# A change to a kernel

A Trainium2 kernel in Tile. Each change is traced through the code before it is run; then its result is given, and at the end why.

## The inputs

From the reference program:

~~~python
D_MODEL = 1024
BATCH = 1
SEQ = 512
DEPTH = 2
CHUNK = 64
Q_BLOCK = 128
A_HEADS = 8
A_HEAD_DIM = 64
A_WIDTH = A_HEADS * A_HEAD_DIM
IDX_HEADS = 8
IDX_DIM = 64
TOPK_MAX = 256
B_HEADS = 8
B_Q_LORA = 384
B_KV_LORA = 256
B_NOPE = 64
B_ROPE = 32
B_QK = B_NOPE + B_ROPE
B_V = 64
B_WIDTH = B_HEADS * B_V
ROPE_BASE = 10000.0
REL_BUCKETS = 32
REL_MAX_DIST = 128
D_FF = 2816
CONV_W = 3
EPS = 1e-6
IN_SIZES = (A_WIDTH, A_WIDTH, A_WIDTH,
            IDX_HEADS * IDX_DIM, IDX_DIM, IDX_HEADS,
            B_Q_LORA, B_KV_LORA, B_ROPE,
            D_MODEL, D_MODEL)
IN_COLS = 3 * A_WIDTH + IDX_HEADS * IDX_DIM + IDX_DIM + IDX_HEADS + B_Q_LORA + B_KV_LORA + B_ROPE + 2 * D_MODEL
kernel_name = "hybrid_dsa_mla_convffn_chunk_causal"
_drawn_inputs = setup_inputs
def setup_inputs(seed: int = 0) -> dict:
    key = jax.random.key(seed)
    ks = jax.random.split(key, 22)
    f32 = jnp.float32
    L = DEPTH
    def lin(k, shape, fan_in):
        return jax.random.normal(k, shape, f32) * fan_in ** -0.5
    def gain(k, shape):
        return 1.0 + 0.02 * jax.random.normal(k, shape, f32)
    return {
        "x": jax.random.normal(ks[0], (BATCH, SEQ, D_MODEL), f32),
        "rel_bias": 0.1 * jax.random.normal(ks[1], (REL_BUCKETS, A_HEADS), f32),
        "norm_mix": gain(ks[2], (L, D_MODEL)),
        "w_in": lin(ks[3], (L, D_MODEL, IN_COLS), D_MODEL),
        "a_q_norm": gain(ks[4], (L, A_HEAD_DIM)),
        "a_k_norm": gain(ks[5], (L, A_HEAD_DIM)),
        "b_cq_norm": gain(ks[6], (L, B_Q_LORA)),
        "b_ckv_norm": gain(ks[7], (L, B_KV_LORA)),
        "b_w_uq": lin(ks[8], (L, B_Q_LORA, B_HEADS * B_QK), B_Q_LORA),
        "b_w_ukv": lin(ks[9], (L, B_KV_LORA, B_HEADS * (B_NOPE + B_V)), B_KV_LORA),
        "b_q_norm": gain(ks[10], (L, B_QK)),
        "b_k_norm": gain(ks[11], (L, B_QK)),
        "w_proj_a": lin(ks[12], (L, A_WIDTH, D_MODEL), A_WIDTH),
        "w_proj_b": lin(ks[13], (L, B_WIDTH, D_MODEL), B_WIDTH),
        "b_gate": 0.01 * jax.random.normal(ks[14], (L, 2 * D_MODEL), f32),
        "w_out": lin(ks[15], (L, D_MODEL, D_MODEL), D_MODEL),
        "norm_ffn": gain(ks[16], (L, D_MODEL)),
        "w_up": lin(ks[17], (L, D_MODEL, 2 * D_FF), D_MODEL),
        "conv_w": lin(ks[18], (L, CONV_W, 2 * D_FF), CONV_W),
        "conv_b": 0.01 * jax.random.normal(ks[19], (L, 2 * D_FF), f32),
        "w_down": lin(ks[20], (L, D_FF, D_MODEL), D_FF),
    }
def setup_inputs(seed=0):
    import zlib
    import numpy as np
    out = dict(_drawn_inputs(seed))
    spreads = {}
    factors = {'rel_bias': 4.607,
     'norm_mix': 3.214,
     'a_q_norm': 8.0,
     'a_k_norm': 8.0,
     'b_cq_norm': 8.0,
     'b_ckv_norm': 8.0,
     'b_q_norm': 8.0,
     'b_k_norm': 8.0,
     'b_gate': 8.0,
     'conv_b': 4.829}
    for name, (base, spread) in spreads.items():
        noise = np.random.default_rng([zlib.crc32(name.encode()), seed]).standard_normal(out[name].shape)
        drawn = base * np.exp(spread * noise) if base else spread * noise
        out[name] = __import__('jax').numpy.asarray(drawn.astype(out[name].dtype))
    for name, factor in factors.items():
        out[name] = (out[name] * factor).astype(out[name].dtype)
    return out
~~~

## The kernel

This version passes the check below. Parts that the changes do not touch are left out, as marked.

~~~python
import math
from contextlib import ExitStack
import numpy as np
import concourse.bass as bass
import concourse.tile as tile
from concourse import mybir
from concourse._compat import with_exitstack
F32 = mybir.dt.float32
F32R = mybir.dt.float32r
BF = mybir.dt.bfloat16
I32 = mybir.dt.int32
AF = mybir.ActivationFunctionType
OP = mybir.AluOpType
AX = mybir.AxisListType
S = 512
D = 1024
DEPTH = 2
D_FF = 2816
KD = D // 128
# ... lines 20 to 28 left out
O_QA, O_KA, O_VA, O_QI, O_KI, O_WI, O_CQ, O_CKV, O_KR, O_GA, O_GB = (
    0, 512, 1024, 1536, 2048, 2112, 2120, 2504, 2760, 2792, 3816)
V_MIX, V_FFN, V_AQ, V_AK, V_CQ, V_CKV, V_BQ, V_BK, V_GATE, V_CONV, V_CB, NV = (
    0, 8, 16, 17, 18, 21, 23, 24, 25, 41, 41 + 6 * NF, 41 + 8 * NF)
RATE_B = [0.85, 0.55, 0.75, 0.55]
RATE_A = [0.95, 1.05, 0.65, 0.95]
RATE_T = 0.2
LAG_S = 22
LAG_T = 4
GAP_B = 12
# ... lines 39 to 47 stand in the diff
TWO = 1
F_RAW = 5
LAG_C = 2
LAG_U = 3
SELPE = 0
UPT = 'DT'
PRE = 1
PBO = 0
VL = 0
TAIL = 1
# ... lines 58 to 63 left out
LO = 'dv'
# ... lines 65 to 68 left out
GA_0 = 0
GBL = 0
LAG_D = [2, 4, 5, 7, 8, 10, 12]
WPOOL = []
WMOD = 1
NEWT = 1
WB = [4, 4, 3]
N_SLOTS = 65
FS = 10
DNV = 1
# ... lines 79 to 85 stand in the diff
GAP_A = 12
BB = 'L'
LAG_N = 16
PSUM = {'D': 2, 'L': 3, 'T': 2, 'Y': 1}
FF_PARTS = ((0, 10), (10, 22))
DOWNS = {0: ((1, True, True), (2, True, True), (3, True, True), (0, True, False)), 10: ((0, False, True), (1, True, True), (2, True, True), (3, True, True))}
UPL = [9]
def dense_plan():
    p = [("qi", m, 1024) for m in range(4)] + [("kiw", 0, 1024)]
    p += [("ckv", j, 1024) for j in range(2)] + [("cq", j, 1024) for j in range(3)]
# ... lines 96 to 108 left out
    for f0, f1 in FF_PARTS:
        for f in range(f0, f1):
            p += [("uv", f, 1024), ("ug", f, 1024)]
        p += [("dn", 11 * mp + kp, 512) for mp, _, _ in DOWNS[f0] for kp in range(f0 // 2, f1 // 2)]
    return p
PLAN = dense_plan()
PLAN_SIZE = sum(128 * n for _, _, n in PLAN)
W_COLS = max(n for _, _, n in PLAN)
class Weights:
    def __init__(self, nc, wd, pool, slot, later):
        self.nc, self.wd, self.pool, self.slot, self.later = nc, wd, pool, slot, later
        self.seq = []
        off = 0
        for l in range(DEPTH):
            for name, idx, n in PLAN:
                self.seq.append((name, idx, n, off))
# ... lines 125 to 131 stand in the diff
    def load(self, i):
        if i >= len(self.seq) or i in self.raw:
            return
        n = self.seq[i][2]
        t = self.pool.tile([128, W_COLS], F32, name=f"wr{i}", tag="wr", bufs=WB[0])
        self.nc.sync.dma_start(t[:, :n], self.source(i, 0, n))
        self.raw[i] = t
    def split(self, i, lag=0):
        if i >= len(self.seq) or i in self.parts:
            return
        n = self.seq[i][2]
        self.load(i)
        t = self.raw[i]
        h = self.pool.tile([128, W_COLS], F32R, name=f"wh{i}", tag="wh", bufs=WB[1])
        o = self.pool.tile([128, W_COLS], F32R, name=f"wl{i}", tag="wl", bufs=WB[1])
        name = self.seq[i][0]
        self.parts[i] = (h, o)
        self.raw[i] = None
        if name == "dn":
            self.split_four(i, t, h, o, lag)
            return
        ins = self.nc.scalar.copy(h[:, :n], t[:, :n])
        if self.pin:
            self.pin(ins)
        if name in DL and not any(self.seq[j][0] == "dn" for j in (i - 1, i - 2)):
            self.low_by_dma(t[:, :n], o[:, :n])
            return
        eng, step = (self.nc.gpsimd, PCH) if name in WPOOL else (self.nc.vector, n)
        def low():
            for a in range(0, n, step):
                c = slice(a, min(n, a + step))
                eng.tensor_tensor(out=o[:, c], in0=t[:, c], in1=h[:, c].bitcast(F32), op=OP.subtract)
        self.later(lag, low)
    def split_four(self, i, t, h, o, lag):
        self.sums(i, t)
        self.nc.scalar.copy(h[:, :896], t[:, 128:1024])
        kp = self.seq[i][1] % 11
# ... lines 169 to 171 left out
        self.later(lag, lambda: self.nc.vector.tensor_tensor(
            out=o[:, :896], in0=t[:, 128:1024], in1=h[:, :896].bitcast(F32), op=OP.subtract))
    def low_by_dma(self, t, o):
        self.nc.scalar.activation(o, t, AF.Copy, scale=-1.0)
        self.nc.gpsimd.dma_start(o.bitcast(F32), t, accum_op=OP.add)
    def sums(self, i, t):
        if t in self.summed:
            return
        self.summed.append(t)
        su = SU2 if self.seq[i][1] % 11 >= FS // 2 else SUMS
        if self.seq[i - WB[1]][0] != "dn":
# ... lines 183 to 185 left out
        g(0)(out=b[:, 4], in0=b[:, 1], in1=b[:, 0], op=OP.subtract)
        g(1)(out=b[:, 5], in0=b[:, 4], in1=b[:, 3], op=OP.subtract)
        g(2)(out=b[:, 6:8], in0=b[:, 0:3:2], in1=b[:, 3:6:2], op=OP.add)
    def get(self, name, idx):
        i = self.at
        assert self.seq[i][:2] == (name, idx), (self.seq[i], name, idx)
        self.at += 1
        self.split(i)
        return self.parts.pop(i)
    def ahead(self):
        for j in range(1, WB[1]):
            self.split(self.at + j, 2)
        for j in range(WB[1], WB[1] + WB[0] - 1):
            self.load(self.at + j)
        if PRE and self.at + WB[1] < len(self.seq) and self.seq[self.at + WB[1]][0] == "dn":
            self.sums(self.at + WB[1], self.raw[self.at + WB[1]])
@with_exitstack
def trunk(ctx: ExitStack, tc: tile.TileContext, xT, wd, vecs, rel, rot_n, onehot, outT):
    nc = tc.nc
    cst = ctx.enter_context(tc.tile_pool(name="cst", bufs=1))
    sb = ctx.enter_context(tc.tile_pool(name="sb", bufs=1))
    ps = ctx.enter_context(tc.tile_pool(name="ps", bufs=1, space=bass.MemoryType.PSUM))
    dr = ctx.enter_context(tc.tile_pool(name="dr", bufs=1, space=bass.MemoryType.DRAM))
    uid = [0]
    def nm(s):
        uid[0] += 1
        return f"{s}_{uid[0]}"
    def slot(s, dt=F32):
        return sb.tile([128, 512], dt, name=nm(s), tag="slot", bufs=N_SLOTS)
    def small(s, shape, dt=F32):
        n = int(np.prod(shape))
        assert n <= 16
        t = sb.tile([128, 16], dt, name=nm(s), tag="small", bufs=48)
# ... lines 219 to 221 left out
    def small_rot():
        t = sb.tile([128, 2, 4, 16], F32, name=nm("rot"), tag="rot", bufs=2)
        return t[:, 0], t[:, 1]
    N_PS = PSUM
    def bank(tag):
        return ps.tile([128, 512], F32, name=nm(tag), tag=tag, bufs=N_PS[tag])
    mm = nc.tensor.matmul
    V, A, G = nc.vector, nc.scalar, nc.gpsimd
    clock = [0]
    pending = []
    def later(n, f):
        if n == 0:
            f()
        else:
            pending.append((clock[0] + n, f))
    def tick(n=1):
        clock[0] += n
        while True:
            ready = next((x for x in pending if x[0] <= clock[0]), None)
            if ready is None:
# ... lines 242 to 244 left out
    def flush():
        while pending:
            pending.pop(0)[1]()
    def hi_lo(src, name, scale=None, lag=1):
        h, o = slot(name + "h", F32R), slot(name + "l", F32R)
        split_into(h, o, src, scale, lag)
        return h, o
    def split_into(h, o, src, scale=None, lag=1):
        if scale is None:
            A.copy(h, src)
            later(lag, lambda: V.tensor_tensor(out=o, in0=src, in1=h.bitcast(F32), op=OP.subtract))
        else:
            A.activation(h, src, AF.Copy, scale=scale)
            later(lag, lambda: V.scalar_tensor_tensor(o, src, scale, h.bitcast(F32), op0=OP.mult, op1=OP.subtract))
    def stack(p, name, t0=0):
        e, o = slot(name + "e", F32R), slot(name + "o", F32R)
        c = slice(t0, 512)
        A.copy(e[0:64, c], p[0:64, c])
        A.copy(o[64:128, c], p[64:128, c])
        def low():
            V.tensor_tensor(out=e[64:128, c], in0=p[0:64, c], in1=e[0:64, c].bitcast(F32), op=OP.subtract)
            V.tensor_tensor(out=o[0:64, c], in0=p[64:128, c], in1=o[64:128, c].bitcast(F32), op=OP.subtract)
        later(1, low)
# ... lines 268 to 275 left out
    def rsqrt(a, shape, quick=False):
        y, t = small("y", shape), small("t", shape)
        V.tensor_scalar(y.bitcast(I32), a.bitcast(I32), -0.5, float(0x5F3759DF), op0=OP.mult, op1=OP.add)
        if not (quick or NEWT):
            for _ in range(3):
# ... lines 281 to 285 left out
        for _ in range(3):
# ... lines 287 to 293 left out
    no_sync = mybir.DependencyInfo(mybir.DependencyClass.NoSync, mybir.DependencyReason.DATA)
    tables = {"now": None, "last": [], "these": []}
    def table(func, out, in_, **kw):
        i = A.activation(out, in_, func, **kw)
        if func != tables["now"]:
            tables.update(now=func, last=tables["these"], these=[])
        for j in tables["last"]:
            tc.add_manual_dep(i.ins, j.ins.name, no_sync, reason="tables change seldom")
        tables["these"].append(i)
        return i
# ... lines 304 to 310 stand in the diff
    warm_bank = bank("T")
    def keep_warm(n, cols):
        for _ in range(n):
            tc.keep_in_program_order(mm(warm_bank[:, :cols], lhsT=warm[:, 0:128], rhs=warm[:, :cols], start=True,
# ... lines 315 to 332 stand in the diff
    G.memset(ident, 1.0)
    G.affine_select(out=ident, in_=ident, pattern=[[1, 128]], compare_op=OP.is_equal, fill=0.0, base=0,
                    channel_multiplier=-1)
    ident_b = cst.tile([128, 128], BF, name="identb")
    G.tensor_copy(ident_b, ident)
    ones = cst.tile([128, 2], F32, name="ones")
    G.memset(ones, 1.0)
    late_q = cst.tile([128, 4, 4], F32, name="lateq")
    late_k = cst.tile([128, 4, 4], F32, name="latek")
    G.memset(late_q, 0.0)
    G.memset(late_k, 0.0)
    for t in range(4):
        G.memset(late_q[0:64, t, t:t + 1], BIG)
        G.memset(late_k[64:128, t, t:t + 1], 1.0)
# ... lines 347 to 353 stand in the diff
    gab = cst.tile([128, 2 * DEPTH], F32, name="gab")
    bias_dram = dr.tile([8, 640], F32, name="biasd")
# ... lines 356 to 368 stand in the diff
            mm(p[0:8, 0:w], lhsT=relb, rhs=oh[n][0:32, 0:w], start=True, stop=True)
            A.copy(tb[n][0:8, 0:w], p[0:8, 0:w])
            nc.scalar.dma_start(bias_dram[:, n * 512:n * 512 + w], tb[n][0:8, 0:w])
        src, dst = bias_dram[:], skew_dram[:]
        nc.scalar.dma_start(bass.AP(tensor=dst.tensor, offset=dst.offset, ap=[[5120, 128], [640, 8], [1, 640]]),
                            bass.AP(tensor=src.tensor, offset=src.offset, ap=[[0, 128], [640, 8], [1, 640]]))
        for l in range(DEPTH):
            for i, q, k, n in ((0, V_AQ, V_AK, 64), (1, V_BQ, V_BK, 96)):
                c = gab[:, 2 * l + i:2 * l + i + 1]
                G.tensor_tensor(out=c, in0=vc(l, q), in1=vc(l, k), op=OP.mult)
                G.tensor_scalar(c, c, n ** -0.5, None, op0=OP.mult)
    class Norm:
        def __init__(self, gain):
            self.gain = gain
            self.h, self.o = [None] * KD, [None] * KD
            self.acc = None
            self.waiting = []
        def parts(self, k, x, lag):
            self.h[k], self.o[k] = hi_lo(x, "hx", self.gain[:, k:k + 1], lag)
        def square(self, k, x, lag):
            q = slot("sq")
            A.activation(q, x, AF.Square)
            if k == 0:
                self.acc = q
            else:
                later(lag, lambda: V.tensor_tensor(out=self.acc, in0=self.acc, in1=q, op=OP.add))
        def finish(self, gap):
            p = bank("T")
# ... lines 397 to 400 left out
            self.epsv = cst.tile([128, 4], F32, name=nm("epsv"))
            self.rstd = cst.tile([128, 4], F32, name=nm("rstd"))
# ... lines 403 to 412 left out
            later(gap, rest)
        def rescale(self, xs, lag, step):
            h2, o2 = [None] * KD, [None] * KD
            self.scaled = h2, o2
            def one(k):
                t = slot("xr")
                V.tensor_tensor(out=t, in0=xs[k], in1=self.row, op=OP.mult)
                h2[k], o2[k] = hi_lo(t, "hr", self.gain[:, k:k + 1], 1)
            for k in range(KD):
                later(lag + step * k, lambda k=k: one(k))
        def after(self, f):
            if self.waiting is None:
                f()
            else:
                self.waiting.append(f)
        @staticmethod
        def spread(col, row):
            p = bank("T")
            for i in range(4):
                nc.tensor.transpose(p[:, i * 128:(i + 1) * 128], col[:, i:i + 1].to_broadcast([128, 128]), ident)
            A.copy(row, p)
    def dense(kt, parts, xh, xl, evac, c0=0, last=True, tag="D", t0=0):
        h, o = parts
        p = bank(tag)
        c = lambda k: slice(c0 + k * 128, c0 + (k + 1) * 128)
        if "d" in LO:
            seq = [(h[:, c(k)], x[k]) for k in range(kt) for x in (xh, xl)] + [(o[:, c(k)], xh[k]) for k in range(kt)]
        else:
            seq = [q for k in range(kt) for q in ((h[:, c(k)], xh[k]), (h[:, c(k)], xl[k]), (o[:, c(k)], xh[k]))]
        for n, (w, x) in enumerate(seq):
            if n and n % 3 == 0:
                yield
            mm(p[:, t0:], lhsT=w, rhs=x[:, t0:], start=n == 0, stop=n == len(seq) - 1, skip_group_check=True)
        if last:
            W.ahead()
        evac(p)
        yield
    def rows(name, grp, nrm, evac):
        pp = [bank("D").rearrange("p (t c) -> p t c", t=2) for _ in range(2)]
        for half in range(2):
            h, o = W.get(name, 2 * grp + half)
            for b in range(2):
                for t in range(2):
                    ts = slice((2 * b + t) * 128, (2 * b + t + 1) * 128)
                    c = lambda k: slice(k * 256, (k + 1) * 256)
                    xs = [(nrm.h[4 * half + k][:, ts], nrm.o[4 * half + k][:, ts]) for k in range(4)]
                    if "r" in LO:
                        seq = [(x, h[:, c(k)]) for k in range(4) for x in xs[k]] + [(xs[k][0], o[:, c(k)])
                                                                                for k in range(4)]
                    else:
                        seq = [q for k in range(4) for q in ((xs[k][0], h[:, c(k)]), (xs[k][1], h[:, c(k)]),
                                                             (xs[k][0], o[:, c(k)]))]
                    for n, (x, w) in enumerate(seq):
                        mm(pp[b][:, t, :], lhsT=x, rhs=w, start=n == 0 and half == 0 and t == 0,
# ... lines 467 to 469 left out
                if b == 1:
                    W.ahead()
                if half:
                    evac(b, pp[b])
# ... lines 474 to 477 left out
    def mix_dense(l, nrm):
        st["qi"] = [None] * 8
        st["gb"], st["ga"] = [None] * 8, [None] * 8
        def evac_qi(m, p):
            st["qi"][2 * m:2 * m + 2] = stack(p, "qi", T_IDX)
        def evac_kiw(p):
            wk = slot("wk")
            A.copy(wk[64:104], p[64:104])
            t = slot("ki")
            V.tensor_tensor(out=t[0:64], in0=p[0:64], in1=nrm.row[0:64], op=OP.mult)
            h, o = slot("kih", F32R), slot("kil", F32R)
            A.copy(h[0:64], t[0:64])
            A.copy(h[64:128], t[0:64])
            def low():
                V.tensor_tensor(out=o[0:64], in0=t[0:64], in1=h[0:64].bitcast(F32), op=OP.subtract)
                V.tensor_copy(o[64:128], o[0:64].bitcast(F32))
            later(2, low)
            st["kih"], st["kil"] = h, o
            later(3, lambda: turn_wk(wk))
        def turn_wk(wk):
            p = bank("T")
# ... lines 499 to 502 left out
            A.copy(wn[:, 0:160], p[:, 0:160])
# ... lines 504 to 509 left out
            V.scalar_tensor_tensor(r2, nrm.rstd, IDX_SCALE, nrm.rstd, op0=OP.mult, op1=OP.mult)
# ... lines 511 to 516 left out
            cos = rotn[:, 0:64].rearrange("p (t c) -> p t c", c=16)
            sin = rotn[:, 64:128].rearrange("p (t c) -> p t c", c=16)
# ... lines 519 to 526 left out
            G.tensor_tensor(out=k3[:, :, 0:16], in0=k3[:, :, 0:16], in1=t3[:, :, 0:16], op=OP.subtract)
            G.tensor_tensor(out=k3[:, :, 16:32], in0=k3[:, :, 16:32], in1=t3[:, :, 16:32], op=OP.add)
            G.tensor_tensor(out=k3, in0=k3, in1=nrm.rstd[:, :, None].to_broadcast([128, 4, 32]), op=OP.mult)
            G.tensor_tensor(out=t3, in0=k3, in1=k3, op=OP.mult)
            ss = cst.tile([128, 4], F32, name=nm("sskr"))
            later(6, lambda: V.tensor_reduce(out=ss, in_=t3, axis=AX.X, op=OP.add))
            st["kr"], st["sskr"] = k3, ss
        raw, sqs = [], []
        def sums(sq, n):
            p = bank("T")
# ... lines 537 to 539 left out
            m = cst.tile([128, 4], F32, name=nm("ms"))
            V.scalar_tensor_tensor(m, p[:, 0:4], 1.0 / n, nrm.epsv, op0=OP.mult, op1=OP.add)
            return m
        def evac_ckv(j, p):
            r, q = slot("ckr"), slot("sqc")
            A.activation(r, p, AF.Copy, scale=vc(l, V_CKV + j))
            A.activation(q, p, AF.Square)
            raw.append(r)
            sqs.append(q)
            if j == 1:
                G.tensor_tensor(out=sqs[0], in0=sqs[0], in1=q, op=OP.add)
                later(LAG_N, ckv_norm)
        def ckv_norm():
            f = rsqrt(sums(sqs, 256), [4])
            row = slot("crow")
            def apply():
                Norm.spread(f, row)
                st["ckvh"], st["ckvl"] = [], []
                later(2, scale)
            def scale():
                for r in raw:
                    V.tensor_tensor(out=r, in0=r, in1=row, op=OP.mult)
                    h, o = hi_lo(r, "ckv")
                    st["ckvh"].append(h)
                    st["ckvl"].append(o)
            later(LAG_N, apply)
        st["cqh"], st["cql"] = [], []
        sqq = []
        def evac_cq(j, p):
            q = slot("sqq")
            A.activation(q, p, AF.Square)
            sqq.append(q)
            if j:
                G.tensor_tensor(out=sqq[0], in0=sqq[0], in1=q, op=OP.add)
            h, o = hi_lo(p, "cq", vc(l, V_CQ + j))
            st["cqh"].append(h)
            st["cql"].append(o)
            if j == 2:
                def f():
                    m = sums(sqq, 384)
                    V.tensor_scalar(m, m, EPS, None, op0=OP.mult)
                    st["epscq"] = m
                later(LAG_N, f)
        def evac_gate(name, m, p):
            g = slot(name)
            if name == "gb" and GBL and not PBO:
                A.copy(g, p)
                late.append((g, nrm.row))
# ... lines 588 to 601 stand in the diff
                i, part, x = q
                ins = mm(pp[i][:, T_IDX:], lhsT=w[i][part], rhs=x, start=k == 0 and x is xh and part == 0,
# ... lines 604 to 629 stand in the diff
        for j in range(2):
            yield from dense(KD, W.get("ckv", j), nrm.h, nrm.o, lambda p, j=j: evac_ckv(j, p))
        for j in range(3):
            yield from dense(KD, W.get("cq", j), nrm.h, nrm.o, lambda p, j=j: evac_cq(j, p))
        done.add("latent")
        def heads(name, grp, gain):
            ss = small("ss", [16])
            nat = []
            def evac(b, p):
                p = p.rearrange("p t c -> p (t c)")
                r, q = slot("raw"), slot("sqa")
                A.copy(r, p)
                A.activation(q, p, AF.Square)
                later(2, lambda: V.tensor_reduce(out=ss[:, 8 * b:8 * b + 8],
                                                 in_=q.rearrange("p (a d) -> p a d", d=64), axis=AX.X, op=OP.add))
                nat.append(r)
                if b == 1:
                    later(2, norm)
            def norm():
                m = small("m", [16])
                V.scalar_tensor_tensor(m.rearrange("p (t h) -> p t h", h=4), ss.rearrange("p (t h) -> p t h", h=4),
                                       1.0 / 64, nrm.epsv[:, :, None].to_broadcast([128, 4, 4]), op0=OP.mult,
                                       op1=OP.add)
                f = rsqrt(m, [16])
                def scale():
# ... lines 655 to 658 left out
                later(LAG_S, scale)
                for pr in range(2):
                    later(LAG_S + LAG_T + 3 * pr, lambda pr=pr: turn(pr))
            def turn(pr):
                p = bank("T")
                for t in range(4):
                    c = (t % 2) * 256 + pr * 128
                    pin(nc.tensor.transpose(p[:, t * 128:(t + 1) * 128], nat[t // 2][:, c:c + 128], ident), t, "A")
                hd = 4 * grp + 2 * pr
                if gain is None:
                    st["qa"][hd:hd + 2] = stack(p, name)
                    return
                for i, (r, r2) in enumerate(((slice(0, 64), slice(64, 128)), (slice(64, 128), slice(0, 64)))):
                    t, low = slot("kah", F32R), slot("kal", F32R)
                    A.activation(t[r], p[r], AF.Copy, scale=gain[r])
                    nc.sync.dma_start(t[r2].bitcast(F32), t[r].bitcast(F32))
                    def rest(t=t, low=low, r=r, r2=r2):
                        V.scalar_tensor_tensor(low[r], p[r], gain[r], t[r].bitcast(F32), op0=OP.mult,
                                               op1=OP.subtract)
                        nc.sync.dma_start(low[r2].bitcast(F32), low[r].bitcast(F32))
                    later(1, rest)
                    st["ka"][hd + i] = t, low
            yield from rows(name, grp, nrm, evac)
        st["qa"], st["ka"] = [None] * 8, [None] * 8
        st["va"] = [[None] * 2 for _ in range(4)]
        def evac_va(grp, b, p):
            for t in range(2):
# ... lines 686 to 688 left out
                split_into(d[:, :, 0:64], d[:, :, 64:128], p[:, t, :].rearrange("p (h c) -> p h c", c=64),
                           nrm.rstd[:, j:j + 1])
        def attn_a(grp):
            yield from heads("qa", grp, None)
            yield from heads("ka", grp, gab[:, 2 * l:2 * l + 1])
            yield from rows("va", grp, nrm, lambda b, p: evac_va(grp, b, p))
            done.add(f"a{grp}")
        cos = rotn[:, 0:64].rearrange("p (t c) -> p t c", c=16)
        sin = rotn[:, 64:128].rearrange("p (t c) -> p t c", c=16)
        def attn_b(g):
            kn, qn = [slot("kn") for _ in range(4)], [slot("qn") for _ in range(4)]
            by_head = lambda x: x[:, 0:400].rearrange("p (h c) -> p h c", c=100)
            k4, q4 = [by_head(x) for x in kn], [by_head(x) for x in qn]
            vb = [slot("vb", F32R) for _ in range(4)]
            ssk, ssq = small("ssk", [4, 4]), small("ssq", [4, 4])
            def squares(p4, ss, n):
                q = slot("sqb")
                q4_ = q[:, 0:4 * n].rearrange("p (h c) -> p h c", c=n)
                A.activation(q4_, p4, AF.Square)
                later(2, lambda: V.tensor_reduce(out=ss, in_=q4_, axis=AX.X, op=OP.add))
            while len(st.get("ckvl", ())) < 2:
                yield
            h, o = W.get("kv", g)
            for t in range(4):
                ts = slice(t * 128, (t + 1) * 128)
                p = bank(BB)
                xs = [(st["ckvh"][k][:, ts], st["ckvl"][k][:, ts]) for k in range(2)]
                seq = ([(x, h, k) for k in range(2) for x in xs[k]] + [(xs[k][0], o, k) for k in range(2)] if "k" in LO
                       else [q for k in range(2) for q in ((xs[k][0], h, k), (xs[k][1], h, k), (xs[k][0], o, k))])
                for n, (x, w, k) in enumerate(seq):
# ... lines 719 to 721 left out
                if t == 3:
                    W.ahead()
                p = p.rearrange("p (h c) -> p h c", c=64)
                A.copy(k4[t][:, :, 0:64], p[:, 0:4])
# ... lines 726 to 729 left out
            def keys():
# ... lines 731 to 734 left out
                def scale():
# ... lines 736 to 742 left out
                later(LAG_S, scale)
            later(3, keys)
            tiles = [W.get("uq", 2 * g + i) for i in range(2)]
            for t in range(4):
                ts = slice(t * 128, (t + 1) * 128)
                p = bank(BB)
                xs = [(st["cqh"][k][:, ts], st["cql"][k][:, ts]) for k in range(3)]
                seq = [(x, 0, k) for k in range(3) for x in xs[k]] + [(xs[k][0], 1, k) for k in range(3)]
# ... lines 751 to 773 left out
            def queries():
# ... lines 775 to 778 left out
                def scale():
# ... lines 780 to 834 left out
    class Feeder:
# ... lines 836 to 839 left out
        def at(self, h):
# ... lines 841 to 852 left out
        for _ in gen:
# ... lines 854 to 874 left out
        for _ in range(TOPK // 8):
# ... lines 876 to 892 left out
    def softmax_end(h, P, sums, hd):
        r = small("rs", [4])
        V.reciprocal(r, sums)
        for i in range(4):
            w = 128 * (i + 1)
            c = slice(P0[i], P0[i] + w)
            if i in NORM_ACT:
                A.activation(P[:, c], P[:, c], AF.Copy, scale=r[:, i:i + 1])
            else:
                V.tensor_scalar(P[:, c], P[:, c], r[:, i:i + 1], None, op0=OP.mult)
    def values(P, v, half, two):
        y = bank("Y")
        parts = {}
        def turn(j):
            p = bank("T")
# ... lines 908 to 916 left out
        def rest(n):
            for _ in range(n):
# ... lines 919 to 930 left out
        A.copy(two["low"][r], y[64:128])
        V.tensor_tensor(out=two["sum"][r], in0=y[0:64], in1=two["low"][r], op=OP.add)
        if half:
            A.copy(two["yh"], two["sum"])
            (G if "Y" in POOL else V).tensor_tensor(out=two["yl"], in0=two["sum"], in1=two["yh"].bitcast(F32),
                                                    op=OP.subtract)
        yield
    def bias_a(h):
        P = sb.tile([128, 1280], F32, name=nm("P"), tag="P", bufs=WB[2])
        M = slot("M")
        a = skew_dram[:]
        nc.sync.dma_start(M, bass.AP(tensor=a.tensor, offset=a.offset + 640 * h + 127, ap=[[5119, 128], [1, 512]]))
# ... lines 943 to 949 left out
    def scores_a(h, P):
# ... lines 951 to 955 left out
        for i in range(4):
            w = 128 * (i + 1)
            p = bank("L")
# ... lines 959 to 964 left out
            V.tensor_tensor_reduce(out=c, in0=p[:, :w], in1=M[:, 512 - w:512] if SELPE else c, op0=OP.add, op1=OP.min, scale=-1.0,
                                   scalar=3e38, accum_out=mx[:, i:i + 1])
            table(AF.Exp, c, c, scale=-1.0, bias=mx[:, i:i + 1], accum_out=sums[:, i:i + 1])
# ... lines 968 to 970 left out
    def turn_b(h):
# ... lines 972 to 974 left out
        for x, gain in ((qn, None), (kn, gab[0:100, 2 * st["l"] + 1:2 * st["l"] + 2])):
            p = bank("T")
# ... lines 977 to 983 left out
    def scores_b(h, P):
# ... lines 985 to 987 left out
        for i in range(4):
            w = 128 * (i + 1)
            p = bank("L")
# ... lines 991 to 999 left out
    def weave(gens, each, others=()):
        live = [g for g in gens if g is not None]
        while live:
            for g in list(live):
                try:
                    next(g)
                except StopIteration:
                    live.remove(g)
                    continue
                tick()
                each()
    def steps(gen, n):
        for _ in range(n):
            if next(gen, None) is None:
                return
    def chain(*gens):
        for g in gens:
            if g is not None:
                yield from g
# ... lines 1019 to 1033 stand in the diff
        fl = Filler(mix_dense(l, nrm))
        if l:
            for k in range(SQ_DOWN, KD):
# ... lines 1037 to 1043 stand in the diff
        tk = top_k()
        def side_tk(n):
            for _ in range(n):
                try:
                    next(tk)
                except StopIteration:
                    return
        due = [0.0]
        def side_0():
            due[0] += RATE_0
# ... lines 1054 to 1058 left out
        def mixer(name, scores, turn, v, each, group):
            st[name + "h"] = [slot(name + "h", F32R) for _ in range(4)]
            st[name + "l"] = [slot(name + "l", F32R) for _ in range(4)]
# ... lines 1062 to 1065 left out
            for h in range(8):
# ... lines 1067 to 1069 left out
                each.at(h)
                if turn:
                    P = sb.tile([128, 1280], F32, name=nm("P"), tag="P", bufs=WB[2])
# ... lines 1073 to 1077 left out
                prev = values(P[0] if type(P) is tuple else P, v(h), h % 2, two)
            return prev
        st["l"] = l
        for _ in range(GAP_B):
# ... lines 1082 to 1093 left out
        for _ in range(GAP_A):
# ... lines 1095 to 1112 left out
        xs = [slot("x") for _ in range(KD)]
        for k in range(KD):
            nc.sync.dma_start(xs[k], xT[k * 128:(k + 1) * 128, :] if l == 0 else x_dram[:, k * 512:(k + 1) * 512])
        flush()
        mh, ml = [None] * 8, [None] * 8
        def evac_pa(m, p):
# ... lines 1119 to 1123 left out
            mh[m], ml[m] = hi_lo(g, "mg")
        for m2 in range(4):
            parts = W.get("pa", m2)
            for m in range(2):
                run(dense(4, parts, yah, yal, lambda p, m=2 * m2 + m: evac_pa(m, p), c0=512 * m, last=m == 1))
        nrm = Norm(vc(l, V_FFN, KD))
        def evac_out(m, p):
            V.tensor_tensor(out=xs[m], in0=p, in1=xs[m], op=OP.add)
            nrm.parts(m, xs[m], 1)
            nrm.square(m, xs[m], 1)
        for m in range(8):
            run(dense(KD, W.get("wo", m), mh, ml, lambda p, m=m: evac_out(m, p)))
        later(4, lambda nrm=nrm: nrm.finish(8))
        act = {}
        left = {}
        def act_pair(kp, c0, c1):
            a, b = slice(0, 256), slice(256, 512)
            t, t2 = slot("t"), slot("t2")
            (G if "0" in ACTP else V).tensor_tensor(out=t[:, a], in0=c0[:, b], in1=c0[:, a], op=OP.subtract)
            (G if "1" in ACTP else V).tensor_tensor(out=t2[:, a], in0=c1[:, b], in1=c0[:, b], op=OP.subtract)
            (G if "2" in ACTP else V).tensor_tensor(out=t[:, b], in0=c1[:, b], in1=t[:, a], op=OP.subtract)
            (G if "3" in ACTP else V).tensor_tensor(out=t2[:, b], in0=c1[:, a], in1=t[:, b], op=OP.subtract)
            d = act[kp] = {}
            if kp % 2 == 0 or not left:
                left["at"] = slot("b11h", F32R), slot("b11l", F32R), a
            else:
                left["at"] = left["at"][:2] + (b,)
            h, o, c = left["at"]
            split_into(h[:, c], o[:, c], c0[:, a], lag=2)
            d["b11"] = h[:, c], o[:, c]
            for n1, n2, src in (("b21", "b22", c1), ("t1", "t2", t), ("t3", "n4", t2)):
                h, o = hi_lo(src, n1, lag=2)
                d[n1], d[n2] = (h[:, a], o[:, a]), (h[:, b], o[:, b])
        def conv(p, f, then, raw):
# ... lines 1158 to 1160 left out
            if raw:
                u = slot("u")
                V.tensor_tensor(out=u, in0=p, in1=nrm.row, op=OP.mult)
# ... lines 1164 to 1194 left out
        def down(mp, pairs, first, last, then):
# ... lines 1196 to 1198 left out
            for kp in pairs[:-TAIL_3] if final else pairs:
                h, o = W.get("dn", 11 * mp + kp)
                begin, end = first and kp == pairs[0], last and kp == pairs[-1]
                seq = []
# ... lines 1203 to 1281 left out
        for f0, f1 in FF_PARTS:
            act.clear()
            left.clear()
            for f in range(f0, f1):
                raw = f < F_RAW
                xh, xo = (nrm.h, nrm.o) if raw else nrm.scaled
# ... lines 1288 to 1307 left out
        nrm = nxt
# ... lines 1309 to 1314 left out
def constants():
# ... lines 1316 to 1318 left out
    rot_n = np.concatenate([np.ascontiguousarray(t.reshape(4, 128, 16).transpose(1, 0, 2)).reshape(128, 64)
                            for t in (cos, sin)], axis=1)
    onehot = np.zeros((32, 640), np.float32)
# ... lines 1322 to 1324 left out
def lay_out(i):
# ... lines 1326 to 1357 left out
    wd = np.empty(DEPTH * PLAN_SIZE, np.float32)
    at = 0
# ... lines 1360 to 1363 left out
    vecs = np.empty((128, DEPTH * NV), np.float32)
# ... lines 1365 to 1369 left out
        for at, n in ((V_AQ, "a_q_norm"), (V_AK, "a_k_norm")):
# ... lines 1371 to 1373 left out
        for at, n in ((V_BQ, "b_q_norm"), (V_BK, "b_k_norm")):
# ... lines 1375 to 1379 left out
    rot_n, onehot = constants()
# ... lines 1381 to 1384 left out
def kernel(**inputs):
# ... lines 1386 to 1389 left out
    for name, a in lay_out(inputs).items():
        arrays[f"in_{name}_dram"] = a
        args.append(nc.dram_tensor(f"in_{name}_dram", a.shape, mybir.dt.from_np(a.dtype), kind="ExternalInput").ap())
    args.append(nc.dram_tensor("out_0_dram", (D, S), F32, kind="ExternalOutput").ap())
# ... lines 1394 to 1398 left out
~~~

## The check

Each version is built for the chip and then run in the instruction-level simulator with its race detector on. The run must end, and the outputs must be finite and agree with the reference within bounds. A version can fail by a data race, a semaphore race, a deadlock, NaN or inf, wrong values, a read of memory that it has not written, or a refusal by the build. The simulator fills memory that was never written with NaN and refuses most reads of bytes that still belong to an earlier tile. Tile gives a tile its slot at its first write; tiles of one tag take their slots in the order in which the code first writes them, while other ready work may be reordered; a deadlock over slots is found when the kernel is built.

## Change 1, to the kernel above

~~~diff
--- before.py
+++ after.py
@@ -39,9 +39,10 @@
 NORM_ACT = [3]
 E_V = [2, 1, 2, 2, 2, 0]
 PT = 0
-WARM = 12
-W0_AT = (0, 3)
-LAG_F = 29
+WARM = 7
+FIRST = 3
+W_PAIR = 2
+LAG_F = 22
 POOL = ''
 SUMS = '2'
 ACTP = '0'
@@ -79,7 +80,7 @@
 LAG_X = 4
 LAG_G = 29
 PINS = 'FS'
-LAG_Q = 4
+SQ_AT = 4
 GB_0 = 4
 GB_1 = 4
 GAP_I = 4
@@ -125,7 +126,7 @@
                 off += 128 * n
         self.raw, self.parts, self.summed = {}, {}, []
         self.pin = None
-        self.at = 2
+        self.at = FIRST
     def source(self, i, lo, hi):
         _, _, n, off = self.seq[i]
         return bass.AP(tensor=self.wd.tensor, offset=self.wd.offset + off + lo, ap=[[n, 128], [1, hi - lo]])
@@ -304,7 +305,6 @@
     W = Weights(nc, wd, sb, slot, later)
     vec = cst.tile([128, DEPTH * NV], F32, name="vec")
     x0 = [slot("x") for _ in range(KD)]
-    w0 = [[], []]
     warm = sb.tile([128, 512], BF, name="warm", tag="slot", bufs=N_SLOTS)
     V.memset(warm, 0.0)
     A.activation(small("first", [2]), warm[:, 0:2], AF.Square)
@@ -315,18 +315,26 @@
                                         stop=True))
     keep_warm(WARM, 512)
     gain0 = cst.tile([128, KD], F32, name="gain0")
-    for k in range(KD):
-        nc.sync.dma_start(x0[k], xT[k * 128:(k + 1) * 128, :])
-        if k == 0:
-            nc.sync.dma_start(gain0, vecs[:, V_MIX:V_MIX + KD])
-        if k in W0_AT:
-            for i in range(2):
-                t = slot("w")
-                c = 512 * W0_AT.index(k)
-                nc.sync.dma_start(t, W.source(i, c, c + 512))
-                w0[i].append(t)
-    W.load(2)
-    nc.sync.dma_start(vec, vecs)
+    rotn = cst.tile([128, 128], F32, name="rotn")
+    relb = cst.tile([32, 8], F32, name="relb")
+    oh = [slot("oh"), slot("oh")]
+    first_w = [slot("w") for _ in range(FIRST)]
+    pair_w = [None]
+    nc.scalar.dma_start(gain0, vecs[:, V_MIX:V_MIX + KD])
+    with tc.manual_schedule(engines={mybir.EngineType.SP}):
+        for k in range(KD):
+            nc.sync.dma_start(x0[k], xT[k * 128:(k + 1) * 128, :])
+            if k == 0:
+                for i in range(FIRST):
+                    nc.sync.dma_start(first_w[i][:, :256], W.source(i, 0, 256))
+            elif k % 2 and k < KD - 1:
+                t = sb.tile([128, W_COLS], F32, name=nm("wr"), tag="wr", bufs=WB[0])
+                src = bass.AP(tensor=wd.tensor, offset=wd.offset + 128 * (k + 1),
+                              ap=[[1024, 128], [128 * 1024, FIRST], [1, 256]])
+                nc.sync.dma_start(t[:, :256 * FIRST].rearrange("p (i c) -> p i c", c=256), src)
+                pair_w.append(t)
+        W.load(FIRST)
+        nc.sync.dma_start(vec, vecs)
     def vc(l, i, n=1):
         return vec[:, l * NV + i:l * NV + i + n]
     ident = cst.tile([128, 128], F32, name="ident")
@@ -347,7 +355,6 @@
     edge = cst.tile([128, 512], F32, name="edge")
     G.memset(edge, 0.0)
     G.memset(edge[0:64, 448:512], OUTSIDE)
-    rotn = cst.tile([128, 128], F32, name="rotn")
     sel = cst.tile([128, 1280], BF, name="sel")
     G.memset(sel[:, 0:128], 0.0)
     G.memset(sel[0:64, 64:128], BIG)
@@ -356,13 +363,7 @@
     skew_dram = dr.tile([128, 8 * 640], F32, name="skewd")
     x_dram = dr.tile([128, KD * 512], F32, name="xd")
     SEL0 = [0, 128, 384, 768]
-    oh = [slot("oh"), slot("oh")]
-    G.dma_start(oh[0][0:32], onehot[:, 0:512])
-    G.dma_start(oh[1][0:32, 0:128], onehot[:, 512:640])
     def late_consts():
-        nc.scalar.dma_start(rotn, rot_n)
-        relb = cst.tile([32, 8], F32, name="relb")
-        nc.scalar.dma_start(relb, rel)
         tb = [slot("tb"), slot("tb")]
         for n, w in ((0, 512), (1, 128)):
             p = bank("T")
@@ -588,14 +589,23 @@
             else:
                 tables["v"] = V.tensor_tensor(out=g, in0=p, in1=nrm.row, op=OP.mult)
             st[name][m] = g
-        def first_block(k, pp):
-            w = [[x[:, k % 4 * 128:k % 4 * 128 + 128] for x in w0[i][k // 4]] for i in range(2)]
+        n_first = 2 if l else FIRST
+        pp = [bank("L") for _ in range(n_first)]
+        if l:
+            ww = [W.get("qi", i) for i in range(2)]
+        while nrm.o[-1] is None:
+            yield
+        def first_block(k):
             xh, xl = nrm.h[k][:, T_IDX:], nrm.o[k][:, T_IDX:]
+            a = k % 2 * 128
+            w = [[x[:, a:a + 128] for x in first_w[i]] if k < 2 else
+                 [x[:, 256 * i + a:256 * i + a + 128] for x in pair_w[k // 2]] for i in range(FIRST)]
             if k == 0:
-                seq = ((0, 0, xh), (0, 0, xl), 3, (0, 1, xh), 6, (1, 0, xh), (1, 0, xl), 3, (1, 1, xh))
+                seq = ((0, 0, xh), 2, (1, 0, xh), 2, (2, 0, xh), 2, (0, 0, xl), (1, 0, xl), (2, 0, xl), (0, 1, xh), 1,
+                       (1, 1, xh), 2, (2, 1, xh))
             else:
-                seq = ((0, 0, xh), (0, 1, xh), (1, 0, xh), (1, 1, xh), (0, 0, xl), (1, 0, xl))
-            for n, q in enumerate(seq):
+                seq = [(i, part, x) for part, x in ((0, xh), (1, xh), (0, xl)) for i in range(FIRST)]
+            for q in seq:
                 if type(q) is int:
                     keep_warm(q, 256)
                     continue
@@ -604,26 +614,19 @@
                          stop=k == KD - 1 and x is xl, skip_group_check=True)
                 if k == 0:
                     tc.keep_in_program_order(ins)
-        pp = [bank("L") for _ in range(2)]
-        if l:
-            ww = [W.get("qi", i) for i in range(2)]
-        while nrm.o[-1] is None:
-            yield
         for k in range(KD):
             if l == 0:
-                first_block(k, pp)
+                first_block(k)
             for i, p in enumerate(pp if l else ()):
                 h, o = (x[:, k * 128:k * 128 + 128] for x in ww[i])
                 mm3(p[:, T_IDX:], h, o, nrm.h[k][:, T_IDX:], nrm.o[k][:, T_IDX:], k == 0, k == KD - 1)
-            if k == 4 and l == 0:
-                W.load(4)
             if k == KD - 1:
                 if l:
                     W.ahead()
-                for i in range(2):
+                for i in range(n_first):
                     evac_qi(i, pp[i])
             yield
-        for i in range(2, 4):
+        for i in range(n_first, 4):
             yield from dense(KD, W.get("qi", i), nrm.h, nrm.o, lambda p, i=i: evac_qi(i, p), t0=T_IDX)
         yield from dense(KD, W.get("kiw", 0), nrm.h, nrm.o, lambda p: nrm.after(lambda: evac_kiw(p)),
                          tag="L")
@@ -1019,15 +1022,41 @@
     nrm = Norm(gain0)
     with tc.manual_schedule(engines={mybir.EngineType.Activation, mybir.EngineType.DVE}):
         for k in range(KD):
+            if k == 0:
+                xh, xl = slot("hxh", F32R), slot("hxl", F32R)
+                nrm.h[0], nrm.o[0] = xh, xl
+                wh = [slot("wh", F32R) for _ in range(FIRST)]
+                wl = [slot("wl", F32R) for _ in range(FIRST)]
+                A.activation(xh, x0[0], AF.Copy, scale=gain0[:, 0:1])
+                V.tensor_copy(wh[0][:, :256], first_w[0][:, :256])
+                for i in range(1, FIRST):
+                    A.copy(wh[i][:, :256], first_w[i][:, :256])
+                V.scalar_tensor_tensor(xl, x0[0], gain0[:, 0:1], xh.bitcast(F32), op0=OP.mult, op1=OP.subtract)
+                for i in range(FIRST):
+                    V.tensor_tensor(out=wl[i][:, :256], in0=first_w[i][:, :256], in1=wh[i][:, :256].bitcast(F32),
+                                    op=OP.subtract)
+                    first_w[i] = wh[i], wl[i]
+                continue
             nrm.parts(k, x0[k], 0)
-            if k in W0_AT:
-                for w in w0:
-                    j = W0_AT.index(k)
-                    w[j] = hi_lo(w[j], "w", lag=0)
-        W.split(2)
-        W.split(3)
-    for k in range(KD):
-        later(LAG_Q + 2 * k, lambda k=k: nrm.square(k, x0[k], 0))
+            if k % 2 and k < KD - 1:
+                n = 256 * FIRST
+                t = pair_w[k // 2 + 1]
+                h = sb.tile([128, W_COLS], F32R, name=nm("wh"), tag="wh", bufs=WB[1])
+                o = sb.tile([128, W_COLS], F32R, name=nm("wl"), tag="wl", bufs=WB[1])
+                A.copy(h[:, :n], t[:, :n])
+                V.tensor_tensor(out=o[:, :n], in0=t[:, :n], in1=h[:, :n].bitcast(F32), op=OP.subtract)
+                pair_w[k // 2 + 1] = h, o
+        nrm.square(0, x0[0], 0)
+        nrm.square(1, x0[1], 0)
+        W.split(FIRST)
+    with tc.manual_schedule(engines={mybir.EngineType.SP}):
+        W.load(FIRST + 1)
+        nc.sync.dma_start(relb, rel)
+        nc.sync.dma_start(oh[0][0:32], onehot[:, 0:512])
+        nc.sync.dma_start(oh[1][0:32, 0:128], onehot[:, 512:640])
+        nc.sync.dma_start(rotn, rot_n)
+    for k in range(2, KD):
+        later(SQ_AT + k, lambda k=k: nrm.square(k, x0[k], 0))
     for l in range(DEPTH):
         st.clear()
         done.clear()
@@ -1037,7 +1066,7 @@
                 later(LAG_2 + STEP_2 * k, lambda k=k, xs=xs, nrm=nrm: nrm.square(k, xs[k], 0))
         later(LAG_F if l == 0 else LAG_G, lambda: nrm.finish(10 if l == 0 else 8))
         if l == 0:
-            later(20, late_consts)
+            later(22, late_consts)
         fl.until("idx")
         fl.fill(GAP_I)
         weave([index_scores()], lambda: fl.fill(1))
~~~

### Trace

1. The diff, in order:
   - Constants: `WARM` 12 to 7, `FIRST = 3`, `W_PAIR` (no printed use), `LAG_F` 29 to 22, `LAG_Q` replaced by `SQ_AT = 4`.
   - `Weights.at` starts at 3 and `w0` goes.
   - Startup loads: x tiles, three `first_w` slots, three pair tiles in tag `wr`, `W.load(3)` and `vec`, under `manual_schedule` for SP. `gain0` moves to the scalar queue.
   - `rotn`, `relb` and `oh` are declared early and loaded through SP.
   - `first_block` handles three outputs in three `L` banks; `W.load(4)` leaves the loop.
   - Startup splits: tile 0 by hand, pairs into tags `wh` and `wl`, two squares early, only `W.split(3)`.
   - A second SP block loads tile 4, `relb`, `oh` and `rotn`. `late_consts` moves from tick 20 to 22.

2. Which weight columns arrive? `PLAN` begins with four `qi` entries of 1024 columns, so `seq` offsets are 0, 131072, 262144, 393216. `W.source(i, 0, 256)` covers K-blocks 0 and 1 for i = 0..2. Pairs are loaded at k = 1, 3, 5 with offsets 256, 512, 768, entry step `128 * 1024`, row step 1024 and run 256. The last run ends at column 1024. The source is [128, 3, 256] and so is the rearranged destination, 768 columns. Dim 0 steps one SBUF row. No access leaves a tile.

3. Do the indices in `first_block` match? `pair_w` is `[None, p1, p3, p5]`; the split replaces indices 1, 2, 3 at k = 1, 3, 5. Block k = 2 reads `pair_w[1]`, a = 0, which is column 256 of each entry. Block k = 3 uses a = 128. Block k = 7 reads `pair_w[3]`, a = 128, columns up to 256*2 + 256 = 768, all written by `h[:, :n]` and `o[:, :n]`. Blocks 0 and 1 read `first_w[i]`, by then the tuple `wh[i], wl[i]`, columns 0..255 written by the copy and the subtraction. Every byte read has a writer earlier in the code.

4. Is each PSUM group well formed? At k = 0 the entries are (0,0,xh), (1,0,xh), (2,0,xh), each with `start` true in its own bank, then three xl and three low products: nine. At k = 1..7 the list is 3 high-xh, 3 low-xh, 3 high-xl; `stop` falls on the last xl of each bank at k = 7. By the Trainium skill's PSUM page a first-flagged matmul clears bits only in its own bank and quadrants. Three separate banks cannot clear one another, and the `keep_warm` matmuls go to a `T` bank. The sums are complete.

5. Are there enough banks? `PSUM['L']` is 3 and `pp` takes exactly 3. `evac_qi` evacuates all three, with the low halves at `later(1, low)`. Tile qi 3 uses tag `D`; kiw is the next `L` writer, after those reads come in code. Layer 1 takes `n_first = 2`, with both gets and `W.ahead()` as before. No cycle.

6. The weight pipeline, tile by tile. `get("qi", 3)` finds `seq[3]` and pops parts; `at` becomes 4. `ahead()` then calls `split(5)`, `split(6)`, `split(7)`. Who splits 4? Nothing before `get("kiw", 0)`, which calls `self.split(4)` with lag 0. So tile 4 does have a writer before its matmuls.

7. Can that late split starve for slots? Tag `wh` has 4: p1, p3, p5, 3. Next first writes are 5, 6, 7, then 4. The first three take the pair slots, freed by blocks k = 2..7, and 4 takes the slot of 3, whose matmuls were issued before `ahead()`. Tag `wl`: the lows of 5, 6, 7 wait two ticks, only one tick precedes the get, so 4 may be written first; p1, p3, p5 and 3 again serve the four. Tile 8 follows once kiw's matmuls free 4. None of the matmuls that release slots depends on a later tile of the tag.

8. Tag `wr`, 4 slots: p1, p3, p5, 3 fill it. `W.load(4)` in the second SP block needs a release; p1's readers are the copy and subtraction at k = 1, earlier in code and waiting on no later SP load. Then 5, 6, 7 reuse p3, p5, 3, all read by the startup splits. Loads 8, 9, 10 wait for readers of 4 to 7; those readers need no later `wr` tile. Strict SP order adds nothing circular: `relb`, `oh` and `rotn` merely wait behind load 4.

9. Moved reads. `relb`, `oh[0][0:32]`, `oh[1][0:32, 0:128]` and `rotn` are written before the layer loop; `late_consts` runs at tick 22 and the rotation code reads `rotn` from a generator that starts later. `gain0` on the scalar queue precedes its first reader in code, and Tile supplies the wait, a DMA wait on the full count. `vec` is loaded before `vc` is read. All are SBUF destinations from DRAM with no cast, legal on these queues.

10. New compute operands. `V.tensor_copy` from F32 to F32R, `A.copy` to F32R and `scalar_tensor_tensor` with a [128,1] scalar all take SBUF operands starting at partition 0. Even if the vector copy rounds differently from the scalar one, `wl` is computed from the stored `wh`, so the pair still sums to the weight. `xh` and `xl` fill `nrm.h[0]` and `nrm.o[0]`, so the loop over `nrm.parts` may start at k = 1.

11. Norm timing. Could `finish` run before all squares? Square 0 sets `acc`, square 1 adds at once with lag 0, and squares 2..7 run at ticks 6..11. `finish` is at tick 22, the rest at 32. The first layer now spends 8 + 8 + 8 = 24 ticks through kiw instead of 32; `nrm.after` holds `evac_kiw` until the row exists. The ckv sums come at least 16 ticks after tick 40, with `epsv` written. `finish` and `late_consts` both fall at tick 22, both using `T`. The lines of `finish` are partly left out; if its bank were held to tick 32, one `T` slot would still serve `late_consts`, whose mm and copy release it. `warm_bank` has its last use at k = 0.

12. Space: `first_w` with splits needs 9 slots where `w0` needed 12; pairs reuse existing tags. No growth of note.

13. Weighing: the riskiest new access is tile 4, skipped by `ahead()` after the counter starts at 3; `self.split(i)` in `get` closes it, and the slot counts of step 7 fit. Hidden lines of `finish` and the manual scheduler's slot handling leave some doubt. The forecast is that the version runs and agrees with the reference.

Verdict before the run: it passes the check (chance of passing: 82 in 100).

### Result

The version passed the check.

## Why change 1 passed

A near version deadlocked:

~~~text
DeadlockException: Deadlock detected!
Tile wr4_118 (needed by I-119, InstDMACopy from kernel.py::138) is waiting for a slot of tag 'wr' of pool 'sb' (bufs=4); all of that tag's slots are held by wr3_115, wr_16_103, wr_17_107, wr_18_111.
If the tiles on a line above must be live at the same time, raise bufs= for their tag or give some of them another tag.
  line 1422, in kernel: with tile.TileContext(nc) as tc:
~~~

From that version to this one:

~~~diff
--- before.py
+++ after.py
@@ -336,9 +336,4 @@
         W.load(FIRST)
         nc.sync.dma_start(vec, vecs)
-        W.load(FIRST + 1)
-        nc.sync.dma_start(relb, rel)
-        nc.sync.dma_start(oh[0][0:32], onehot[:, 0:512])
-        nc.sync.dma_start(oh[1][0:32, 0:128], onehot[:, 512:640])
-        nc.sync.dma_start(rotn, rot_n)
     def vc(l, i, n=1):
         return vec[:, l * NV + i:l * NV + i + n]
@@ -1055,4 +1050,10 @@
         nrm.square(1, x0[1], 0)
         W.split(FIRST)
+    with tc.manual_schedule(engines={mybir.EngineType.SP}):
+        W.load(FIRST + 1)
+        nc.sync.dma_start(relb, rel)
+        nc.sync.dma_start(oh[0][0:32], onehot[:, 0:512])
+        nc.sync.dma_start(oh[1][0:32, 0:128], onehot[:, 512:640])
+        nc.sync.dma_start(rotn, rot_n)
     for k in range(2, KD):
         later(SQ_AT + k, lambda k=k: nrm.square(k, x0[k], 0))
~~~

The place most likely to break was `W.load(FIRST + 1)`. Tag `wr` has `WB[0]` = 4 slots, and startup fills all four: three pair tiles at k = 1, 3, 5, then `W.load(FIRST)`. The fifth tile, number 4, can be written only when a reader frees one.

In this version that load stands in a second SP block after the split block. The first pair tile's readers, `A.copy(h[:, :n], t[:, :n])` and the subtraction into `o[:, :n]`, are therefore already traced. They need tags `wh` and `wl`, and no later `wr` tile.

The near version put the same load in the first SP block, ahead of those readers. Its message names `wr4_118` as waiting and `wr3_115`, `wr_16_103`, `wr_17_107`, `wr_18_111` as holders: exactly these four tiles. Only the place of the load and of the four constant loads after it differs.

The rule, from the message and the placement: under SP `manual_schedule`, a load that needs a fifth slot must have nothing behind it in the pinned order that the readers that free one need. The data flow alone has no cycle; but in the near version `oh[0]` and `oh[1]`, of tag `slot`, were pinned behind load 4 and first written in the code ahead of `xh`, of the same tag, and the readers of the pair tiles are pinned behind `xh`. The deadlock arose in the build, so that version gave no program for a chip.

The trace in hindsight. Step 8 decided it: it counted four `wr` tiles and closed the fifth on readers "earlier in code" that wait on nothing behind load 4; in the near version they waited, through `oh`, on loads behind it. Step 13 ranked tile 4's late split as the riskiest access; the near run points to the order of its load instead. Step 7 rested on the left-out `DL`, step 11 on the left-out `Filler` and `finish`. The pass settles the doubts over `finish` and over the manual scheduler's slots, the slots already in the build; it is no run on the chip.

To carry over. When a change puts loads under `manual_schedule`, count the tiles of each tag against its `bufs`, and check that the readers that free a slot for the first load beyond that count need nothing pinned behind that load, the first writes of other tags included.
